# A change to a kernel

A Trainium2 kernel in raw Bass. Each change is traced through the code before it is run; then its result is given, and at the end why.

## The inputs

From the reference program:

~~~python
D_MODEL = 1024
BATCH = 1
SEQ = 512
DEPTH = 1
CHUNK = 64
RWKV_HEADS = 16
RWKV_HEAD_DIM = 64
RWKV_DIM = RWKV_HEADS * RWKV_HEAD_DIM
DECAY_LORA = 64
ICL_LORA = 64
GATE_LORA = 128
RWKV_COLS = 3 * RWKV_DIM + DECAY_LORA + ICL_LORA + GATE_LORA
RWKV_SPLITS = (RWKV_DIM, 2 * RWKV_DIM, 3 * RWKV_DIM, 3 * RWKV_DIM + DECAY_LORA, 3 * RWKV_DIM + DECAY_LORA + ICL_LORA)
GN_EPS = 64e-5
ATT_HQ = 16
ATT_HKV = 4
ATT_GROUP = ATT_HQ // ATT_HKV
ATT_DH = 64
WINDOW = 128
WINDOW_CHUNKS = WINDOW // CHUNK
Q_COLS = ATT_HQ * ATT_DH
KV_COLS = ATT_HKV * ATT_DH
QKV_COLS = Q_COLS + 2 * KV_COLS
N_BRANCH = 2
GATE_COLS = N_BRANCH * D_MODEL
IN_COLS = RWKV_COLS + QKV_COLS + GATE_COLS
D_FF = 2816
CONV_WIDTH = 3
RMS_EPS = 1e-6
NEG_INF = -1e30
kernel_name = 'hybrid_rwkv7_swa_sink_convffn'
_drawn_inputs = setup_inputs
def setup_inputs(seed: int = 0) -> dict:
    key = jax.random.key(seed)
    ks = jax.random.split(key, 32)
    f32 = jnp.float32
    L = DEPTH
    def nrm(k, shape, scale):
        return jax.random.normal(k, shape, f32) * scale
    return {
        'x': nrm(ks[0], (BATCH, SEQ, D_MODEL), 1.0),
        'norm1_g': 1.0 + nrm(ks[1], (L, D_MODEL), 0.05),
        'w_in': nrm(ks[2], (L, D_MODEL, IN_COLS), D_MODEL ** -0.5),
        'rwkv_mu': jax.random.uniform(ks[3], (L, RWKV_COLS), f32),
        'w0': jax.random.uniform(ks[4], (L, RWKV_DIM), f32, -6.0, 0.0),
        'w2': nrm(ks[5], (L, DECAY_LORA, RWKV_DIM), 0.1),
        'a0': nrm(ks[6], (L, RWKV_DIM), 0.5),
        'a2': nrm(ks[7], (L, ICL_LORA, RWKV_DIM), ICL_LORA ** -0.5),
        'g2': nrm(ks[8], (L, GATE_LORA, RWKV_DIM), GATE_LORA ** -0.5),
        'k_k': 0.85 + nrm(ks[9], (L, RWKV_DIM), 0.05),
        'k_a': 1.0 + nrm(ks[10], (L, RWKV_DIM), 0.05),
        'r_k': nrm(ks[11], (L, RWKV_HEADS, RWKV_HEAD_DIM), 0.1),
        'lnx_w': 1.0 + nrm(ks[12], (L, RWKV_DIM), 0.05),
        'lnx_b': nrm(ks[13], (L, RWKV_DIM), 0.02),
        'b_qkv': nrm(ks[14], (L, QKV_COLS), 0.02),
        'attn_sink': nrm(ks[15], (L, ATT_HQ), 1.0),
        'gate_b': nrm(ks[16], (L, GATE_COLS), 0.1),
        'w_proj_a': nrm(ks[17], (L, RWKV_DIM, D_MODEL), RWKV_DIM ** -0.5),
        'w_proj_b': nrm(ks[18], (L, Q_COLS, D_MODEL), Q_COLS ** -0.5),
        'w_out': nrm(ks[19], (L, D_MODEL, D_MODEL), D_MODEL ** -0.5),
        'norm2_g': 1.0 + nrm(ks[20], (L, D_MODEL), 0.05),
        'w_up': nrm(ks[21], (L, D_MODEL, 2 * D_FF), D_MODEL ** -0.5),
        'conv_w': nrm(ks[22], (L, CONV_WIDTH, 2 * D_FF), CONV_WIDTH ** -0.5),
        'conv_b': nrm(ks[23], (L, 2 * D_FF), 0.02),
        'w_down': nrm(ks[24], (L, D_FF, D_MODEL), D_FF ** -0.5),
        'normf_g': 1.0 + nrm(ks[25], (D_MODEL,), 0.05),
    }
def setup_inputs(seed=0):
    import zlib
    import numpy as np
    out = dict(_drawn_inputs(seed))
    spreads = {}
    factors = {'w2': 4.484,
     'k_k': 4.216,
     'k_a': 3.26,
     'lnx_w': 3.757,
     'lnx_b': 8.0,
     'b_qkv': 4.393,
     'attn_sink': 8.0,
     'gate_b': 4.425,
     'conv_b': 4.033}
    for name, (base, spread) in spreads.items():
        noise = np.random.default_rng([zlib.crc32(name.encode()), seed]).standard_normal(out[name].shape)
        drawn = base * np.exp(spread * noise) if base else spread * noise
        out[name] = __import__('jax').numpy.asarray(drawn.astype(out[name].dtype))
    for name, factor in factors.items():
        out[name] = (out[name] * factor).astype(out[name].dtype)
    return out
~~~

## The kernel

This version passes the check below. Parts that the changes do not touch are left out, as marked.

~~~python
from contextlib import ExitStack, contextmanager
import numpy as np
import concourse.bass as bass
from concourse import mybir
F32 = mybir.dt.float32
F32R = mybir.dt.float32r
F16 = mybir.dt.float16
U32 = mybir.dt.uint32
ALU = mybir.AluOpType
ACT = mybir.ActivationFunctionType
AX = mybir.AxisListType.X
P = 128
T = 512
D = 1024
# ... lines 15 to 17 left out
HD = 64
PAIRS = 8
DFF = 2816
FT = DFF // P
RW = 3328
QKV = 1536
AC = 64
# ... lines 25 to 27 left out
NEG = -1e30
# ... lines 29 to 32 left out
DOWN_K = (8, 8, FT - 16)
PARAMS, N_PAR = {}, 0
for _name, _n in (("g1", 8), ("gn2", 8), ("mu", 26), ("w0", 8), ("a0", 8), ("kk", 8), ("ka", 8),
                  ("rk", 8), ("lw", 8), ("lb", 8), ("bq", 12), ("bg", 16),
                  ("cw0", 2 * FT), ("cw1", 2 * FT), ("cw2", 2 * FT), ("cb", 2 * FT)):
    PARAMS[_name] = (N_PAR, _n)
# ... lines 39 to 42 left out
        self.eng, self.sem, self.base, self.k = eng, sem, 0, 0
# ... lines 44 to 55 left out
def build(nc, x, norm1_g, w_in, rwkv_mu, w0, w2, a0, a2, g2, k_k, k_a, r_k, lnx_w, lnx_b,
          b_qkv, attn_sink, gate_b, w_proj_a, w_proj_b, w_out, norm2_g, w_up, conv_w,
          conv_b, w_down, normf_g, out):
    with ExitStack() as ctx:
        def sb(name, shape, dt=F32):
            return ctx.enter_context(nc.sbuf_tensor(name, shape, dt))
        def sem(name):
            return ctx.enter_context(nc.semaphore(name))
# ... lines 64 to 72 left out
        notfirst = sb("notfirst", [P, AC * 9])
        par = sb("par", [P, N_PAR])
        col = {name: par[:, o:o + n] for name, (o, n) in PARAMS.items()}
# ... lines 76 to 79 left out
        sink = sb("sink", [P, 8])
        lora = sb("lora", [P, D])
        g2s = sb("g2s", [P, D])
        lora_w_in = sb("lora_w_in", [P, T])
        lora_a_in = sb("lora_a_in", [P, T])
# ... lines 85 to 94 left out
        K = 1024
        def size(shape, dt):
            return (int(np.prod(shape[1:])) * (2 if dt == F16 else 4) + 31) // 32 * 32
        def at(off, name, shape, dt=F32):
# ... lines 99 to 108 left out
        XHL, ZR, QR, KVR = 0, 32 * K, 80 * K, 96 * K
        WR = KVR + 2 * 2 * (T + AC) * 4
# ... lines 111 to 114 left out
        kb = at(KVR, "kb", [P, 2, AC + T])
        vb = at(KVR + 2 * (T + AC) * 4, "vb", [P, 2, AC + T])
        xt = at(ZR, "xt", [P, NT, D])
        junk = at(QR, "junk", [P, D])
        rows = at(QR + 4 * K, "rows", [P, 3, P])
# ... lines 120 to 122 left out
        qc = take("qc", [P, KT, AC])
        kc = take("kc", [P, 2, 2, P])
        vc = take("vc", [P, 2, P])
        vtok = take("vtok", [P, 2, 4, HD])
# ... lines 127 to 139 left out
        vp = take("vp", [P, NT, 4, HD])
        e = take("e", [P, NT, C + 1])
        vfix = take("vfix", [P, T])
# ... lines 143 to 160 left out
        up = take("up", [P, 4, HD])
        zp = take("zp", [P, 4, HD])
# ... lines 163 to 177 left out
        gs = at(KVR + 28 * K + 8 * K, "gs", [P, 2, 2, T])
        ta = at(KVR + 8 * K, "ta", [P, 2, T])
        xblk = at(KVR + 12 * K, "xblk", [P, 2, NT, P])
        hh = at(ZR, "hh", [P, FT, T], F32R)
        hl = at(ZR + 2 * K * FT, "hl", [P, FT, T], F32R)
        X1 = ZR + 4 * K * FT
        x1 = at(X1, "x1", [P, KT, T])
        sq1 = at(X1 + 16 * K, "sq1", [P, 2, T])
        rs1 = at(X1 + 20 * K, "rs1", [P, T])
        ot = at(X1 + 16 * K, "ot", [P, 2, T])
        junk2 = at(X1 + 23 * K, "junk2", [P, NT, P])
        ysums = at(X1 + 22 * K, "ysums", [P, NT, KT])
        xnh = at(XHL, "xnh", [P, KT, T], F32R)
        xnl = at(XHL + 16 * K, "xnl", [P, KT, T], F32R)
        cg = at(X1 + 22 * K, "cg", [P, T])
        cv = at(X1 + 24 * K, "cv", [P, T])
        gf = at(X1 + 26 * K, "gf", [P, D])
        yt = at(XHL, "yt", [P, NT, D])
        gates = nc.dram_tensor("gates_scratch", (16, P, T), F32, kind="Internal").ap()
        ps = [ctx.enter_context(nc.psum_tensor(f"ps{b}", [P, T], F32)) for b in range(8)]
        loaded = [sem(f"loaded{b}") for b in range(RAW)]
        w_hi = sem("w_hi")
        w_lo = sem("w_lo")
        slot_done = sem("slot_done")
        ps_free = sem("ps_free")
        half_read = sem("half_read")
        consts = sem("consts")
        pool_chain = sem("pool_chain")
# ... lines 206 to 211 stand in the diff
        par_ready = sem("par_ready")
        x_sq = sem("x_sq")
        x_scaled = sem("x_scaled")
        x_t = sem("x_t")
        xh_ready = sem("xh_ready")
        xl_ready = sem("xl_ready")
        gst_free = [sem(f"gst_free{b}") for b in range(2)]
        gate_stored = [sem(f"gate_stored{b}") for b in range(2)]
        gate_in = [sem(f"gate_in{b}") for b in range(2)]
        gate_ready = sem("gate_ready")
        win_in = sem("win_in")
        scores_ps = sem("scores_ps")
        vwin_in = sem("vwin_in")
        vtok_ps = sem("vtok_ps")
        vtok_ready = sem("vtok_ready")
        sc_ready = sem("sc_ready")
        exp_done = sem("exp_done")
        probs_ready = sem("probs_ready")
        pt_ps = sem("pt_ps")
        pt_ready = sem("pt_ready")
        o_ps = sem("o_ps")
        o_done = sem("o_done")
        lora_copied = sem("lora_copied")
        g2_copied = sem("g2_copied")
        pair_done = sem("pair_done")
        lora_ps = sem("lora_ps")
        sq_ready = sem("sq_ready")
# ... lines 239 to 320 left out
        w_pb_v = w_proj_b[0].rearrange("(h k p) c -> h p k c", h=2, p=HD)
        w_q_v = w_in[0, :, RW:RW + D].rearrange("(k p) (h t c) -> h p k t c", p=P, h=2, c=HD)
        w_k_v = w_in[0, :, RW + D:RW + QKV].rearrange("(k p) (b h t c) -> b h p k t c", p=P, b=2,
                                                      h=2, c=HD)
        x_v = x[0].rearrange("(j p) c -> p j c", p=P)
        out_v = out[0].rearrange("(j p) c -> p j c", p=P)
        def flat(ap):
            return ap.rearrange("p a b -> p (a b)")
        def load_values(n, b):
            return (n - b) * 8 + 32
        block = ctx.enter_context(nc.Block())
        @block.sync
        def _(sp):
            def load(n, b, pieces, reuse=True):
                if reuse:
                    sp.wait_ge(w_lo, n - 3)
                for dst, src in pieces:
                    sp.dma_start(dst, src).then_inc(loaded[b], 16)
            def by_k(b, src, kn=KT):
                h = kn // 2
                return [(raw[:, b, 0:h, :], src[:, 0:h]), (raw[:, b, h:kn, :], src[:, h:kn])]
            def by_col(b, lo, hi):
                return [(raw[:, b, :, 0:HD], lo), (raw[:, b, :, HD:P], hi)]
            for j in range(NT):
                sp.dma_start(xt[:, j, :], x_v[:, j, :]).then_inc(x_in[j], 16)
            for n in range(2):
                load(n, n, by_k(n, w_in_v[:, :, 3 * D + n * P:3 * D + (n + 1) * P]), reuse=False)
            o = PARAMS["bq"][0]
            bq, bk = b_qkv[0][0:D], b_qkv[0][D:QKV]
            bqv = bq.rearrange("(h t d) -> h t d", h=2, d=HD)
            bkv = bk.rearrange("(b h t d) -> b h t d", b=2, h=2, d=HD)
            for h in range(2):
                dst = rows[:, 0, h * HD:(h + 1) * HD]
# ... lines 354 to 365 stand in the diff
                     reuse=n >= RAW)
            for u in range(4):
                b = (2 + u) % RAW
                kv, g = divmod(u, 2)
                load(N_QKV + 8 + u, b, by_col(b, w_k_v[kv][0][:, :, g, :], w_k_v[kv][1][:, :, g, :]))
            with sp.Fori(0, 6) as i:
                for u in range(4):
                    b = (2 + u) % RAW
                    load(i * 4 + N_RKV + u, b, by_k(b, w_in_v[:, :, bass.ts(i * 4 + u, P)]))
            with sp.Fori(0, 4) as i:
                for u in range(4):
                    b = (2 + u) % RAW
                    load(i * 4 + N_GATE + u, b,
                         by_k(b, w_in_v[:, :, RW + QKV:][:, :, bass.ts(i * 4 + u, P)]))
            with sp.Fori(0, 4) as i:
                for u in range(4):
                    b = (2 + u) % RAW
                    cols = bass.ts(i * 2 + u // 2, P)
                    if u % 2 == 0:
                        pieces = by_k(b, w_pa_v[:, :, cols])
                    else:
                        pieces = [(raw[0:HD, b], w_pb_v[0][:, :, cols]),
                                  (raw[HD:P, b], w_pb_v[1][:, :, cols])]
                    load(i * 4 + N_PROJ + u, b, pieces)
            with sp.Fori(0, 2) as i:
                for u in range(4):
                    b = (2 + u) % RAW
                    load(i * 4 + N_OUT + u, b, by_k(b, w_out_v[:, :, bass.ts(i * 4 + u, P)]))
            with sp.Fori(0, FT // 2) as i:
                for u in range(4):
                    b = (2 + u) % RAW
                    src = w_up_v[:, :, (u % 2) * DFF:][:, :, bass.ts(i * 2 + u // 2, P)]
                    load(i * 4 + N_UP + u, b, by_k(b, src))
            with sp.Fori(0, 2) as i:
                for u in range(12):
                    b = (2 + u) % RAW
                    m, s = divmod(u, 3)
                    src = w_down_v[:, 8 * s:8 * s + DOWN_K[s], bass.ts(i * 4 + m, P)]
                    load(i * 12 + N_DOWN + u, b, by_k(b, src, DOWN_K[s]))
            for n in range(N_END, N_END + 2):
                load(n, n % RAW, by_k(n % RAW, w_down_v[:, 0:2, 0:P], 2))
            for j in range(NT):
                sp.wait_ge(out_ready[j % 2], j // 2 + 1)
                sp.dma_start(out_v[:, j, :], yt[:, j, :]).then_inc(stored, 16)
            sp.wait_ge(stored, 16 * NT)
        @block.gpsimd
        def _(pool):
            chain = Chain(pool, pool_chain)
            def diagonal(t, value):
                chain(pool.memset(t[:, :], 0.0))
                chain(pool.affine_select(out=t[:, :], in_=t[:, :], compare_op=ALU.not_equal,
                                         fill=value, base=0, pattern=[[-1, P]],
                                         channel_multiplier=1))
# ... lines 419 to 424 stand in the diff
            chain(pool.memset(ones[:, :], 1.0))
            for t, value in ((headones, 1.0), (headmean, 1.0 / HD)):
                chain(pool.memset(t[:, :], 0.0))
                for h in range(2):
                    chain(pool.memset(t[h * HD:(h + 1) * HD, h * HD:(h + 1) * HD], value))
            chain(pool.memset(causal[:, :], 1.0))
            for o, op in ((0, ALU.is_gt), (C, ALU.is_ge)):
                chain(pool.affine_select(out=causal[:, o:o + C], in_=causal[:, o:o + C],
                                         compare_op=op, fill=0.0, base=0, pattern=[[1, C]],
                                         channel_multiplier=-1))
            chain(pool.memset(level_mask[:, :, :], 0.0))
            for lv in range(LEVELS):
                m = 1 << lv
                view = level_mask[:, lv, :].rearrange("p (a b c) -> p a b c", b=2, c=m)[:, :, 0, :]
                chain(pool.memset(view, 1.0))
                n = P // (2 * m)
                chain(pool.affine_select(out=view, in_=view, compare_op=ALU.is_ge, fill=0.0,
                                         base=-m, pattern=[[-2 * m, n], [0, m]],
                                         channel_multiplier=1))
                chain(pool.affine_select(out=view, in_=view, compare_op=ALU.is_ge, fill=0.0,
                                         base=2 * m - 1, pattern=[[2 * m, n], [0, m]],
# ... lines 446 to 470 stand in the diff
                pool.wait_ge(ps_free, i * 2 + N_GATE + u + 1)
                pool.dma_start(gates[i * 2 + u], gst[:, u, :]).then_inc(gate_stored[u], 16)
            def gate_out_done(i, u):
                pool.wait_ge(gate_stored[u], i * 16 + 16)
                pool.sem_inc(gst_free[u], 1)
            with pool.Fori(0, 7) as i:
                for u in range(2):
                    gate_out(i, u)
                    gate_out_done(i, u)
            gate_out(7, 0)
            def copies(p):
                pool.tensor_copy(lorap[:, :], lora[:, bass.ts(p, P)]).then_inc(lora_copied, 1)
            def gate_copy(p):
                pool.tensor_copy(g2p[:, :], g2s[:, bass.ts(p, P)]).then_inc(g2_copied, 1)
            def remainder(p):
                pool.wait_ge(n1_ready, p + 1)
                pool.tensor_tensor(n2[:, :, :, :], gb[:, :, :, 0:C], n1[:, :, :, :], ALU.subtract)\
                    .then_inc(n2_ready, 1)
            def to_chunk_end(n):
                k_p = z[:, bass.ds(n + 8, 1), :].rearrange("p a t -> p (a t)")
                pool.wait_ge(kmod_ready, n + 1)
                pool.tensor_tensor(k_p, z[:, bass.ds(n, 1), :].rearrange("p a t -> p (a t)"),
                                   kmod[:, :], ALU.mult).then_inc(rk_product, 1)
                pool.wait_ge(exps_ready, n + 1)
                pool.tensor_tensor(t0[:, :].rearrange("p (j t) -> p j t", t=C),
                                   ei[:, :].rearrange("p (j t) -> p j t", t=C),
                                   e[:, :, C:C + 1].to_broadcast([P, NT, C]), ALU.mult)\
# ... lines 498 to 503 left out
            pool.wait_ge(misc_in, 16 * 11)
# ... lines 505 to 507 left out
            chain(pool.memset(bp[HD:P, 0, :], 0.0))
            chain(pool.memset(bp[0:HD, 1, :], 0.0))
            chain(pool.memset(kp[HD:P, 0, :], 0.0))
            chain(pool.memset(kp[0:HD, 1, :], 0.0))
# ... lines 512 to 517 left out
            pool.memset(zp[:, 1:3, :], 0.0).then_inc(consts, 1)
# ... lines 519 to 535 left out
            pool.wait_ge(pair_done, PAIRS)
            def gates_back(m, b):
                pool.dma_start(gl[:, b, 0, :], gates[m]).then_inc(gate_in[b], 16)
                pool.dma_start(gl[:, b, 1, :], gates[m + 8]).then_inc(gate_in[b], 16)
            for m in range(2):
                gates_back(m, m)
            with pool.Fori(0, 3) as i:
                for u in range(2):
                    pool.wait_ge(mix_ready, i * 2 + u + 1)
                    gates_back(i * 2 + 2 + u, u)
            for m in range(2):
                pool.dma_start(xblk[:, m], x_v[:, :, bass.ts(m, P)]).then_inc(xblk_in[m], 16)
            with pool.Fori(0, 3) as i:
                for u in range(2):
                    pool.wait_ge(slot_done, i * 2 + N_OUT + u + 1)
                    pool.dma_start(xblk[:, u], x_v[:, :, bass.ts(i * 2 + 2 + u, P)])\
                        .then_inc(xblk_in[u], 16)
            pool.dma_start(gf[:, :], normf_g.rearrange("(o n) -> o n", o=1).to_broadcast([P, D]))\
                .then_inc(gf_in, 16)
            pool.wait_ge(gf_in, 16)
        @block.scalar
        def _(act):
            chain = Chain(act, act_chain)
            def split(n, b, hb, first=False):
                act.wait_ge(loaded[b], load_values(n, b))
                if not first:
                    act.wait_ge(slot_done, n - 1)
                act.activation(flat(whi[:, hb]), flat(raw[:, b]), ACT.Copy).then_inc(w_hi, 1)
# ... lines 564 to 572 stand in the diff
            act.wait_ge(consts, 1)
            for j in range(NT):
                act.wait_ge(x_in[j], 16)
                chain(act.activation(junk[:, :], xt[:, j, :], ACT.Square,
                                     accum_out=stat[:, j:j + 1]))
            act.activation(stat[:, 4:8], stat[:, 0:4], ACT.Sqrt, scale=1.0 / D,
                           bias=eps_col[:, 0:1]).then_inc(x_sq, 1)
            act.wait_ge(par_t, 1)
            act.activation(par[:, :], ps[7][:, 0:N_PAR], ACT.Copy).then_inc(par_ready, 1)
            act.wait_ge(par_ready, 1)
            split(0, 0, 0, first=True)
            split(1, 1, 1, first=True)
            for k in range(KT):
                act.wait_ge(x_t, k + 1)
                act.activation(xh[:, k, :], ps[2 + k % 4][:, :], ACT.Copy,
                               scale=col["g1"][:, k:k + 1]).then_inc(xh_ready, 1)
            def keep(dst, n, bank, mt):
                act.wait_ge(slot_done, n + 1)
                act.activation(dst, ps[bank][:, :], ACT.Copy, scale=omu[:, mt:mt + 1] if
                               isinstance(mt, int) else omu[:, bass.ds(mt, 1)]).then_inc(half_read, 1)
            act.wait_ge(consts, 2)
            act.wait_ge(par_ready, 2)
            split(2, 2, 0)
            keep(mixed[:, 0, :], 0, 0, 24)
            split(3, 3, 1)
            keep(mixed[:, 1, :], 1, 1, 25)
            act.wait_ge(ps_free, 2)
            act.activation(lora_w_in[0:HD, :], mixed[0:HD, 0, :], ACT.Tanh)
            act.activation(lora_a_in[HD:P, :], mixed[HD:P, 0, :], ACT.Copy)
            act.activation(lora_g_in[:, :], mixed[:, 1, :], ACT.Sigmoid)
            def biased(dst, n, bank, func, bias):
                act.wait_ge(slot_done, n + 1)
                act.activation(dst, ps[bank][:, :], func, bias=bias).then_inc(ps_free, 1)
            oq = PARAMS["bq"][0]
            act.wait_ge(ps_free, N_QKV)
            with act.Fori(0, 2) as i:
                for u in range(4):
                    n, m = i * 4 + N_QKV + u, i * 4 + u
                    split(n + 2, u % RAW, u % 2)
                    biased(q[:, bass.ds(m, 1), :], n, u % 2, ACT.Identity,
                           par[:, bass.ds(m + oq, 1)])
            for u in range(4):
                n = N_QKV + 8 + u
                split(n + 2, u % RAW, u % 2)
                biased((kb, vb)[u // 2][:, u % 2, AC:], n, u % 2, ACT.Identity,
                       par[:, oq + 8 + u:oq + 9 + u])
            def window(c):
                act.activation(qc[:, :, :], q[:, :, bass.ds(c * AC, AC)], ACT.Copy,
                               scale=HD ** -0.5)
                act.activation(kc[0:HD, :, 0, :], kb[0:HD, :, bass.ds(c * AC, P)], ACT.Copy)
                act.activation(kc[HD:P, :, 1, :], kb[HD:P, :, bass.ds(c * AC, P)], ACT.Copy)\
                    .then_inc(win_in, 1)
            def values(c):
                act.activation(vc[:, :, :], vb[:, :, bass.ds(c * AC, P)], ACT.Copy)\
                    .then_inc(vwin_in, 1)
            def values_back(c):
                act.wait_ge(vtok_ps, c + 1)
                act.activation(vtok[:, :, 0:4:3, :],
                               ps[4][:, 0:2 * P].rearrange("p (g h v) -> p g h v", g=2, h=2),
                               ACT.Copy).then_inc(vtok_ready, 1)
# ... lines 633 to 638 left out
            def rkv(i, u):
                n, m = i * 4 + N_RKV + u, i * 4 + u
                split(n + 2, u % RAW, u % 2)
                keep(z[:, m:m + 1, :] if isinstance(m, int) else z[:, bass.ds(m, 1), :], n, u % 2, m)
# ... lines 643 to 657 left out
            def attend(i, c, w, follow=2):
                def gate_tile(u):
                    n = i * 4 + N_GATE + 2 * w + u
                    act.wait_ge(gst_free[u], c + 1)
                    biased(gst[:, u, :], n, u, ACT.Identity,
                           par[:, bass.ds(i * 4 + og + 2 * w + u, 1)])
                if follow == 0:
                    table(ACT.Sqrt)
                act.wait_ge(pt_ps, c + 1)
                for g in range(2):
                    act.activation(flat(pt[:, 4 * g:4 * g + 4, :]), ps[5 + g][:, :], ACT.Copy)\
                        .then_inc(pt_ready, 1)
                if follow > 0:
                    exponentials(c + 1)
                split(i * 4 + N_GATE + 2 * w + 2, 2 * w, 0)
                gate_tile(0)
                if follow > 1:
                    window(c + 2)
                if follow > 0:
                    values_back(c + 1)
                if follow > 1:
                    values(c + 2)
                split(i * 4 + N_GATE + 2 * w + 3, 2 * w + 1, 1)
                gate_tile(1)
            og = PARAMS["bg"][0]
            with act.Fori(0, 3) as i:
                for w in range(2):
                    attend(i, i * 2 + w, w)
# ... lines 686 to 694 stand in the diff
            def key_norm_back(n):
                act.wait_ge(kn_ps, n + 1)
                act.activation(kqn[:, :], ps[6][:, :], ACT.Copy).then_inc(kqn_ready, 1)
            def decay_tanh(n):
                act.wait_ge(lora_ps, n * 2 + 1)
                act.activation(t0[:, :], ps[5][:, :], ACT.Tanh, scale=0.5,
                               bias=whalf[:, bass.ds(n, 1)]).then_inc(tanh_ready, 1)
            def rate_tanh(n):
                act.wait_ge(lora_ps, n * 2 + 2)
                act.activation(t1[:, :], ps[7][:, :], ACT.Tanh, scale=0.5,
                               bias=ahalf[:, bass.ds(n, 1)]).then_inc(tanh_ready, 1)
            def exponentials_of(n, par2):
                act.wait_ge(rel_ready, n + 1)
                cum = wcum[:, :].rearrange("p (j t) -> p j t", t=C)
                act.activation(e[:, :, 1:C + 1], t0[:, :].rearrange("p (j t) -> p j t", t=C), ACT.Exp)
                act.activation(e[:, :, 0:1], cum[:, :, C // 2 - 1:C // 2], ACT.Exp, scale=-1.0)
                act.activation(em[:, par2, :].unsqueeze(2), cum[:, :, C // 2 - 1:C // 2], ACT.Exp)
                act.activation(dtot[:, par2, :].unsqueeze(2), cum[:, :, C - 1:C], ACT.Exp)
                act.activation(ei[:, :], t0[:, :], ACT.Exp, scale=-1.0).then_inc(exps_ready, 1)
                table(ACT.Sqrt)
            def norm_head(d):
                act.wait_ge(out_ps, d + 1)
                act.activation(ysb[:, :], ps[6][:, :], ACT.Copy).then_inc(y_copied, 1)
            def norm_square(d):
                act.wait_ge(yc_ready, d + 1)
                act.activation(ysq[:, :], ysb[:, :], ACT.Square).then_inc(ysq_ready, 1)
            def deviation(d):
                act.wait_ge(var_ps, d + 1)
                act.activation(ystd[:, :], ps[4][:, 0:2 * NT], ACT.Sqrt, bias=eps_col[:, 1:2])\
                    .then_inc(std_ready, 1)
            def copies(n, d):
# ... lines 726 to 728 left out
                act.activation(n1[:, :, :, :], gb[:, :, :, 0:C], ACT.Copy).then_inc(n1_ready, 1)
# ... lines 730 to 732 left out
                act.activation(flat(btok), ps[0][:, :], ACT.Copy).then_inc(tok_ready, 1)
                act.activation(flat(ktok), ps[1][:, :], ACT.Copy).then_inc(tok_ready, 1)
            def group(t, g):
                return t[:, 2 * g:2 * g + 2].rearrange("p j h t -> p (j h t)")
            def invert(n, par2, d, following=True):
                def transposed(lv):
                    for g in range(2):
                        act.wait_ge(x_ps, n * (2 * LEVELS) + (2 * lv + g + 1))
                        act.activation(group(xx, g), ps[2 * g + 1][:, :], ACT.Copy)\
                            .then_inc(x_ready, 1)
                for lv in range(LEVELS):
                    if lv:
                        transposed(lv - 1)
                        act.wait_ge(y_ps, n * (2 * LEVELS - 2) + (2 * lv - 1))
                        act.activation(group(yy, 0), ps[0][:, :], ACT.Copy).then_inc(y_ready[0], 1)
# ... lines 748 to 752 left out
                    if lv == 2:
                        act.wait_ge(rk_product, n + 1)
                        act.activation(z[:, bass.ds(n + 8, 1), :], z[:, bass.ds(n + 8, 1), :],
                                       ACT.Copy, scale=pcol("rk", n)).then_inc(rk_ready, 1)
# ... lines 757 to 761 left out
                for g in range(2):
                    act.wait_ge(r_ps, n * 2 + g + 1)
                    act.activation(v1[:, 2 * g:2 * g + 2].rearrange("p j h t -> p (j h t)"),
                                   ps[2 * g][:, :], ACT.Copy).then_inc(r_ready, 1)
# ... lines 766 to 768 left out
            def pcol(name, n):
                return par[:, bass.ds(n + PARAMS[name][0], 1)]
# ... lines 771 to 789 left out
            def hi_part(dst, src, i):
                act.activation(flat(dst[:, 2 * i:2 * i + 2]), flat(src[:, 2 * i:2 * i + 2]),
                               ACT.Copy).then_inc(yh_ready, 1)
# ... lines 793 to 803 left out
            with act.Fori(0, 4) as i:
                for u in range(4):
# ... lines 806 to 811 left out
                    if u % 2:
                        act.wait_ge(mix_ready, m + 1)
                        act.activation(mh[:, bass.ds(m, 1), :], ta[:, u // 2, :], ACT.Copy)\
                            .then_inc(mh_ready, 1)
            with act.Fori(0, 2) as i:
                for u in range(4):
# ... lines 818 to 824 left out
                    act.activation(x1[:, bass.ds(m, 1), :], ps[u % 2][:, :], ACT.Copy)\
# ... lines 826 to 831 left out
            for k in range(KT):
                act.wait_ge(xs_ready, k + 1)
                act.activation(xnh[:, k, :], sq1[:, k % 2, :], ACT.Copy,
                               scale=col["gn2"][:, k:k + 1]).then_inc(xnh_ready, 1)
            with act.Fori(0, FT // 2) as i:
                for u in range(4):
# ... lines 838 to 840 left out
                    c, half = (cg, cv)[u % 2], (u % 2) * FT
                    act.activation(c[:, :], ps[u % 2][:, :], ACT.Identity,
                                   scale=par[:, bass.ds(j + (PARAMS["cw2"][0] + half), 1)],
                                   bias=par[:, bass.ds(j + (PARAMS["cb"][0] + half), 1)])\
# ... lines 845 to 848 left out
                    else:
                        act.wait_ge(h_ready, j + 1)
                        act.activation(hh[:, bass.ds(j, 1), :], cv[:, :], ACT.Copy)\
# ... lines 852 to 872 left out
            for j in (1, 3):
                act.activation(yt[:, j, :], yt[:, j, :], ACT.Copy, scale=stat[:, 8 + j:9 + j])\
                    .then_inc(out_ready[1], 1)
        @block.vector
        def _(dve):
# ... lines 878 to 882 left out
            def lo_part(dst, src, hi, s, k):
                dve.tensor_tensor(dst, src, hi.bitcast(F32), ALU.subtract).then_inc(s, k)
# ... lines 885 to 890 left out
            dve.tensor_scalar(whalf[:, :], col["w0"], 0.5, None, ALU.mult)
            dve.tensor_scalar(ahalf[:, :], col["a0"], 0.5, None, ALU.mult)
# ... lines 893 to 901 left out
            om = PARAMS["mu"][0]
            def shift(dst, n, bank, mt):
                dve.wait_ge(half_read, n + 1 if isinstance(n, int) and n < 2 else n - (N_RKV - 2) + 1)
                dve.scalar_tensor_tensor(dst[:, 1:T], ps[bank][:, 0:T - 1],
                                         par[:, bass.ds(mt + om, 1)], dst[:, 1:T], ALU.mult,
# ... lines 907 to 914 left out
            def maxima(c):
                mask = notfirst[:, bass.ds(c * AC, P)].unsqueeze(1).to_broadcast([P, 4, P])
# ... lines 917 to 923 left out
                chain(dve.tensor_tensor(mx[:, :], mx[:, :], sink[:, :], ALU.max))
                dve.tensor_scalar(nmx[:, :], mx[:, :], -1.0, None, ALU.mult)
                dve.tensor_tensor(es[:, :], sink[:, :], mx[:, :], ALU.subtract)\
                    .then_inc(sc_ready, 1)
            def normalise(c):
# ... lines 929 to 931 left out
                dve.tensor_tensor(sc[:, :, :], sc[:, :, :],
                                  den[:, :].unsqueeze(2).to_broadcast([P, 8, P]), ALU.mult)\
                    .then_inc(probs_ready, 1)
            def rkv(i, u):
                n, m = i * 4 + N_RKV + u, i * 4 + u
                split(n + 2, u % RAW, u % 2)
                dst = z[:, m:m + 1, :] if isinstance(m, int) else z[:, bass.ds(m, 1), :]
                shift(dst.rearrange("p a t -> p (a t)"), n, u % 2, m)
            dve.wait_ge(ps_free, N_RKV)
            dve.wait_ge(misc_in, 16 * 11)
# ... lines 942 to 950 left out
            def attend(i, c, w, last=False):
# ... lines 952 to 955 left out
                dve.tensor_copy(q[:, :, bass.ds(c * AC, AC)],
                                ps[7][:, :].rearrange("p (t s) -> p t s", s=AC))\
# ... lines 958 to 966 left out
            def pcol(name, n):
                return par[:, bass.ds(n + PARAMS[name][0], 1)]
            def tile(n):
                return z[:, bass.ds(n, 1), :].rearrange("p a t -> p (a t)")
            def chunks(t):
                return t.rearrange("p (j t) -> p j t", t=C)
            def decays(n):
# ... lines 974 to 977 left out
                dve.tensor_tensor(chunks(t0[:, :]), chunks(wcum[:, :]),
                                  chunks(wcum[:, :])[:, :, C // 2 - 1:C // 2].to_broadcast(
                                      [P, NT, C]), ALU.subtract).then_inc(rel_ready, 1)
            def prepare(n, par2):
                r_p, k_p = tile(n), tile(n + 8)
                def key():
                    dve.wait_ge(kqn_ready, n + 1)
                    dve.scalar_tensor_tensor(kkn[:, :], k_p, pcol("kk", n), kqn[:, :], ALU.mult,
# ... lines 986 to 989 left out
                def factor():
                    chain(dve.tensor_scalar(t2[:, :], t1[:, :], 1.0, pcol("ka", n), ALU.subtract,
# ... lines 992 to 997 left out
                def a_tilde():
                    dve.wait_ge(exps_ready, n + 1)
                    if isinstance(n, int) and n == 0:
                        dve.wait_ge(consts, 3)
# ... lines 1002 to 1009 left out
                def padded(dst, src, h, last=False):
                    def piece():
                        hs = slice(h * HD, (h + 1) * HD)
                        ins = dve.tensor_tensor(dst[hs, h, :], src[hs, :], ei[hs, :], ALU.mult)
# ... lines 1014 to 1019 left out
            def value_tokens(n):
                dve.wait_ge(tok_ps, n + 1)
                dve.tensor_copy(vp[:, :, 0:4:3, :],
                                ps[2][:, :].rearrange("p (j h v) -> p j h v", h=2, v=HD))\
                    .then_inc(vp_ready, 1)
            def spread(dst, src):
                return dve.tensor_copy(dst[:, :].rearrange("p (u v) -> p u v", v=HD),
                                       src[:, :].unsqueeze(2).to_broadcast([P, 2 * NT, HD]))
# ... lines 1028 to 1036 left out
            def masked(n, f):
                dst = (gb, gk)[f // 4][:, f % 4]
                dve.wait_ge(g_ps, n * 8 + f + 1)
                dve.memset(carrier[:, f:f + 1], 0.0)
                dve.copy_predicated(dst, causal[:, :].bitcast(U32).unsqueeze(1)
                                    .to_broadcast([P, 2, 2 * C]),
# ... lines 1043 to 1051 left out
            def scaled_output(d):
                dve.wait_ge(rstd_ps, d + 1)
                chain(dve.scalar_tensor_tensor(ysb[:, :], ysb[:, :], pcol("lw", d), ps[4][:, :],
                                               ALU.mult, ALU.mult))
            def with_bonus(d):
                chain(dve.scalar_tensor_tensor(ysb[:, :], ysb[:, :], pcol("lb", d), tile(d + 8),
# ... lines 1058 to 1061 left out
            def invert(n, d, following=True):
                for lv in range(LEVELS):
                    for g in range(2):
                        dve.wait_ge(v_ps, n * (2 * LEVELS) + (2 * lv + g + 1))
                        mask = level_mask[:, lv, :].unsqueeze(1).to_broadcast([P, 4, C])
# ... lines 1067 to 1069 left out
                    if lv == 0:
                        for g in range(2):
# ... lines 1072 to 1074 left out
                            dve.tensor_tensor(yg, vg, ident16[:, :].unsqueeze(1).to_broadcast(
# ... lines 1076 to 1145 left out
            def y_lo(t, i):
                dst, src, hi = ((yal, z, yah), (ybl, q, ybh))[t]
                dve.wait_ge(yh_ready, 4 * t + i + 1)
                lo_part(flat(dst[:, 2 * i:2 * i + 2]), flat(src[:, 2 * i:2 * i + 2]),
# ... lines 1150 to 1161 left out
            with dve.Fori(0, 4) as i:
                for u in range(4):
# ... lines 1164 to 1170 left out
                    else:
# ... lines 1172 to 1177 left out
                        lo_part(ml[:, bass.ds(m, 1), :], ta[:, u // 2, :].unsqueeze(1),
                                mh[:, bass.ds(m, 1), :], ml_ready, 1)
# ... lines 1180 to 1192 left out
            dve.tensor_copy(rs1[:, :].rearrange("p (j c) -> p j c", c=P),
                            stat[:, 4:8].unsqueeze(2).to_broadcast([P, NT, P]))\
# ... lines 1195 to 1209 left out
            with chain.loop(FT // 2, 4) as i:
                for u in range(4):
                    n, j = i * 4 + N_UP + u, i * 2 + u // 2
                    split(n + 2, u % RAW, u % 2)
                    c, half = (cg, cv)[u % 2], (u % 2) * FT
                    dve.wait_ge(half_read, n - (N_UP - 26) + 1)
                    chain(dve.scalar_tensor_tensor(
                        c[:, 1:T], ps[u % 2][:, 0:T - 1],
                        par[:, bass.ds(j + (PARAMS["cw1"][0] + half), 1)], c[:, 1:T],
                        ALU.mult, ALU.add))
                    dve.scalar_tensor_tensor(
                        c[:, 2:T], ps[u % 2][:, 0:T - 2],
                        par[:, bass.ds(j + (PARAMS["cw0"][0] + half), 1)], c[:, 2:T],
                        ALU.mult, ALU.add).then_inc(ps_free, 1)
                    if u % 2:
# ... lines 1225 to 1229 left out
                        dve.tensor_tensor(hl[:, bass.ds(j, 1), :], cv[:, :],
                                          hh[:, bass.ds(j, 1), :].bitcast(F32),
                                          ALU.subtract).then_inc(hl_ready, 1)
            dve.wait_ge(gf_in, 16)
            def gained(t, b):
                dve.wait_ge(y_sq, t + 1)
                cols = bass.ds(t * P, P)
                ins = dve.tensor_tensor(yt[:, :, cols],
                                        ps[2 + b][:, :].rearrange("p (j c) -> p j c", c=P),
                                        gf[:, cols].unsqueeze(1).to_broadcast([P, NT, P]),
                                        ALU.mult)
                ins.then_inc(y_gained, 1)
            with dve.Fori(0, 2) as i:
                for u in range(12):
# ... lines 1244 to 1248 left out
                    if u % 3 == 2:
                        m = i * 4 + u // 3
                        xm = x1[:, bass.ds(m, 1), :]
# ... lines 1252 to 1254 left out
                            .then_inc(ps_free, 1)
                split(i * 12 + N_DOWN + 13, 3, 1)
                gained(i * 4 + 3, 1)
            dve.wait_ge(y_sq, KT)
            dve.tensor_reduce(stat[:, 0:4], ysums[:, :, :], AX, ALU.add).then_inc(ysum_ready, 1)
            dve.wait_ge(y_rms, 1)
            dve.reciprocal(stat[:, 8:12], stat[:, 4:8]).then_inc(ysum_ready, 1)
            dve.wait_ge(ysum_ready, 2)
            dve.wait_ge(y_gained, KT)
            for j in (0, 2):
                dve.tensor_scalar(yt[:, j, :], yt[:, j, :], stat[:, 8 + j:9 + j], None, ALU.mult)\
                    .then_inc(out_ready[0], 1)
        @block.tensor
        def _(pe):
            def product(n, hb, bank, hi, lo, kn=KT, first=True, last=True, tile_n=None,
                        before_last=None, ready=None):
                pe.wait_ge(w_lo, n + 1)
                if first and tile_n is not None:
                    pe.wait_ge(ps_free, tile_n - 1)
                for k in range(kn):
                    if ready:
                        ready(k)
                    pe.matmul(ps[bank][:, :], whi[:, hb, k, :], hi(k), start=first and k == 0,
                              stop=False)
                    pe.matmul(ps[bank][:, :], whi[:, hb, k, :], lo(k), start=False, stop=False)
                    if k == kn - 1 and before_last:
                        before_last()
                    ins = pe.matmul(ps[bank][:, :], wlo[:, hb, k, :], hi(k), start=False,
# ... lines 1283 to 1289 stand in the diff
                o += n
            ins.then_inc(par_t, 1)
            pe.wait_ge(x_scaled, NT)
            for k in range(KT):
                if k >= 4:
                    pe.wait_ge(xl_ready, k - 3)
                for j in range(NT):
                    ins = pe.transpose(ps[2 + k % 4][:, j * P:(j + 1) * P],
                                       xt[:, j, k * P:(k + 1) * P], ident[:, :])
                ins.then_inc(x_t, 1)
            def xs(t):
                return lambda k: t[:, k, :]
            for n in range(2):
                product(n, n % 2, n % 2, xs(xh), xs(xl),
                        ready=(lambda k: pe.wait_ge(xl_ready, k + 1)) if n == 0 else None)
            def tiles(i, n0):
                for u in range(4):
                    n = i * 4 + n0 + u
                    product(n, u % 2, u % 2, xs(xh), xs(xl), tile_n=n)
                    if isinstance(n, int) and n == N_RKV:
                        attention_scores(0)
                        values(0)
            def attention_scores(c):
                pe.wait_ge(win_in, c + 1)
                for g in range(2):
                    for ii in range(2):
                        t = 4 * g + 2 * ii
                        ins = pe.matmul(ps[2 + g][:, ii * 2 * P:(ii + 1) * 2 * P],
                                        flat(qc[:, t:t + 2, :]), flat(kc[:, g, :, :]),
# ... lines 1319 to 1330 left out
            def attend(i, c, w, last=False):
# ... lines 1332 to 1341 left out
                for u in range(8):
                    if u % 4 == 0:
                        pe.wait_ge(pt_ready, c * 2 + u // 4 + 1)
                    g, ii, half = u // 4, (u // 2) % 2, u % 2
                    t = 4 * g + 2 * ii
                    ins = pe.matmul(ps[7][:, t * AC:(t + 2) * AC],
                                    flat(vtok[:, g, 2 * half:2 * half + 2, :]), pt[:, u, :],
                                    start=half == 0, stop=half == 1)
# ... lines 1350 to 1360 left out
            def decay_lora(n):
                pe.wait_ge(lora_copied, n + 1)
                pe.matmul(ps[5][:, :], lorap[:, :], lora_w_in[:, :], start=True, stop=True)\
                    .then_inc(lora_ps, 1)
            def rate_lora(n):
                pe.matmul(ps[7][:, :], lorap[:, :], lora_a_in[:, :], start=True, stop=True)\
                    .then_inc(lora_ps, 1)
            def by_token(bank, src, heads):
                for j in range(NT):
                    ins = pe.matmul(ps[bank][:, 2 * j:2 * j + 2], src[:, j * C:(j + 1) * C],
                                    heads[:, 0:P:HD], start=True, stop=True)
                return ins
            def turned(bank, src):
                for j in range(NT):
                    ins = pe.transpose(ps[bank][:, j * P:(j + 1) * P], src[:, j * P:(j + 1) * P],
# ... lines 1376 to 1390 left out
            def bonus(d):
                pe.wait_ge(rk_ready, d + 1)
                pe.matmul(ps[5][:, :], headones[:, :],
                          z[:, bass.ds(d + 8, 1), :].rearrange("p a t -> p (a t)"), start=True,
# ... lines 1395 to 1402 left out
            def scores(n, par2, d):
                pe.wait_ge(ops_ready, n + 1)
                for f in range(8):
                    src, j = (bp, kp)[f // 4], f % 4
# ... lines 1407 to 1410 left out
                    for h in range(2):
                        ins = pe.matmul(ps[f % 4][:, h * 2 * C:(h + 1) * 2 * C],
                                        src[:, h, j * C:(j + 1) * C], ar[:, par2, j, :],
# ... lines 1414 to 1419 left out
                for b, src in ((0, t2), (1, t0), (2, vfix)):
                    ins = turned(b, src)
# ... lines 1422 to 1594 left out
            with pe.Fori(0, 2) as i:
                for u in range(12):
                    n = i * 12 + N_DOWN + u
                    m, s = divmod(u, 3)
# ... lines 1599 to 1606 left out
_INS = ["x", "norm1_g", "w_in", "rwkv_mu", "w0", "w2", "a0", "a2", "g2", "k_k", "k_a", "r_k",
        "lnx_w", "lnx_b", "b_qkv", "attn_sink", "gate_b", "w_proj_a", "w_proj_b", "w_out",
        "norm2_g", "w_up", "conv_w", "conv_b", "w_down", "normf_g"]
# ... lines 1610 to 1622 left out
~~~

## The check

Each version is built for the chip and then run in the instruction-level simulator with its race detector on. The run must end, and the outputs must be finite and agree with the reference within bounds. A version can fail by a data race, a semaphore race, a deadlock, NaN or inf, wrong values, a read of memory that it has not written, or a refusal by the build. The simulator fills memory that was never written with NaN and refuses most reads of bytes that still belong to an earlier tile. The race detector takes semaphore waits and drains, with what follows from them, as order. Queue order serves between TensorE's matmuls and transposes, except in the row-tile case below; on another engine it does not order a compute instruction's write after an earlier compute instruction's read, whatever the distance. It also counts as data races, when nothing orders them, two engines on one PSUM bank and 32-partition quadrant, reads included; two matmuls from different row tiles of one tiling mode into one bank and quadrant; and two Pool instructions in which different Q7 cores both read or both write the same 16 partitions, the cores being counted from each operand's start partition. A wait on an engine's compute instruction covers its earlier compute instructions. Most reads of SBUF or PSUM bytes last written under another tensor's name are refused, padding included.

## Change 1, to the kernel above

~~~diff
--- before.py
+++ after.py
@@ -206,6 +206,7 @@
         act_chain = sem("act_chain")
         dve_chain = sem("dve_chain")
         rows_in = sem("rows_in")
+        rows_in_pool = sem("rows_in_pool")
         misc_in = sem("misc_in")
         x_in = [sem(f"x_in{j}") for j in range(NT)]
         par_t = sem("par_t")
@@ -354,12 +355,6 @@
                 sp.dma_start(dst[o:o + 8], bqv[h]).then_inc(rows_in, 16)
                 sp.dma_start(dst[o + 8:o + 10], bkv[0][h]).then_inc(rows_in, 16)
                 sp.dma_start(dst[o + 10:o + 12], bkv[1][h]).then_inc(rows_in, 16)
-            for i in range(3):
-                src = conv_w[0][i].rearrange("(n p) -> n p", p=P)
-                dst = rows[(i % 2) * 44:(i % 2) * 44 + 44, 1 + i // 2, :]
-                sp.dma_start(dst, src).then_inc(rows_in, 16)
-            sp.dma_start(rows[44:88, 2, :], conv_b[0].rearrange("(n p) -> n p", p=P))\
-                .then_inc(rows_in, 16)
             for t in range(8):
                 n = N_QKV + t
                 load(n, n % RAW, by_col(n % RAW, w_q_v[0][:, :, t, :], w_q_v[1][:, :, t, :]),
@@ -419,6 +414,37 @@
             diagonal(ident, 1.0)
             pool.wait_ge(pool_chain, chain.k)
             pool.memset(eps_col[:, 0:1], 1e-6).then_inc(consts, 1)
+            for name, src in (("ka", k_a[0]), ("rk", r_k[0].rearrange("h d -> (h d)")),
+                              ("lw", lnx_w[0]), ("lb", lnx_b[0])):
+                o, n = PARAMS[name]
+                pool.dma_start(rows[o:o + n, 0, :], src.rearrange("(n p) -> n p", p=P))\
+                    .then_inc(rows_in_pool, 16)
+            for i in range(3):
+                src = conv_w[0][i].rearrange("(n p) -> n p", p=P)
+                dst = rows[(i % 2) * 44:(i % 2) * 44 + 44, 1 + i // 2, :]
+                pool.dma_start(dst, src).then_inc(rows_in_pool, 16)
+            pool.dma_start(rows[44:88, 2, :], conv_b[0].rearrange("(n p) -> n p", p=P))\
+                .then_inc(rows_in_pool, 16)
+            chain(pool.memset(notfirst[:, :], 0.0))
+            chain(pool.memset(notfirst[:, 0:AC], NEG))
+            chain(pool.memset(lora_w_in[HD:P, :], 0.0))
+            chain(pool.memset(lora_a_in[0:HD, :], 0.0))
+            chain(pool.memset(kb[:, :, 0:AC], 0.0))
+            chain(pool.memset(vb[:, :, 0:AC], 0.0))
+            chain(pool.memset(kc[0:HD, :, 1, :], 0.0))
+            chain(pool.memset(vtok[:, :, 1:3, :], 0.0))
+            pool.memset(kc[HD:P, :, 0, :], 0.0).then_inc(consts, 1)
+            pool.dma_start(lora[0:HD, :], w2[0]).then_inc(misc_in, 16)
+            pool.dma_start(lora[HD:P, :], a2[0]).then_inc(misc_in, 16)
+            pool.dma_start(g2s[:, :], g2[0]).then_inc(misc_in, 16)
+            sv = attn_sink[0].rearrange("(half g ii b) -> b g ii half", half=2, g=2, ii=2)
+            for b in range(2):
+                for u in range(4):
+                    g, ii = divmod(u, 2)
+                    src = sv[b][g][ii:ii + 1].to_broadcast([HD, 2])
+                    pool.dma_start(sink[b * HD:(b + 1) * HD, 2 * u:2 * u + 2], src,
+                                   allow_slow_non_contiguous=True).then_inc(misc_in, 16)
+            pool.wait_ge(consts, 2)
             diagonal(ident16, 1.0)
             diagonal(nident16, -1.0)
             chain(pool.memset(eps_col[:, 1:2], 64e-5))
@@ -446,25 +472,6 @@
                                          channel_multiplier=-1))
             chain(pool.memset(notstart[:, :], 1.0))
             chain(pool.memset(notstart[:, :].rearrange("p (j t) -> p j t", t=C)[:, :, 0:1], 0.0))
-            chain(pool.memset(notfirst[:, :], 0.0))
-            chain(pool.memset(notfirst[:, 0:AC], NEG))
-            chain(pool.memset(lora_w_in[HD:P, :], 0.0))
-            chain(pool.memset(lora_a_in[0:HD, :], 0.0))
-            chain(pool.memset(kb[:, :, 0:AC], 0.0))
-            chain(pool.memset(vb[:, :, 0:AC], 0.0))
-            chain(pool.memset(kc[0:HD, :, 1, :], 0.0))
-            chain(pool.memset(vtok[:, :, 1:3, :], 0.0))
-            pool.memset(kc[HD:P, :, 0, :], 0.0).then_inc(consts, 1)
-            pool.dma_start(lora[0:HD, :], w2[0]).then_inc(misc_in, 16)
-            pool.dma_start(lora[HD:P, :], a2[0]).then_inc(misc_in, 16)
-            pool.dma_start(g2s[:, :], g2[0]).then_inc(misc_in, 16)
-            sv = attn_sink[0].rearrange("(half g ii b) -> b g ii half", half=2, g=2, ii=2)
-            for b in range(2):
-                for u in range(4):
-                    g, ii = divmod(u, 2)
-                    src = sv[b][g][ii:ii + 1].to_broadcast([HD, 2])
-                    pool.dma_start(sink[b * HD:(b + 1) * HD, 2 * u:2 * u + 2], src,
-                                   allow_slow_non_contiguous=True).then_inc(misc_in, 16)
             for u in range(2):
                 pool.sem_inc(gst_free[u], 1)
             def gate_out(i, u):
@@ -564,9 +571,7 @@
             def table(func):
                 act.activation(spare[:, :], eps_col[:, 0:1], func)
             for name, src in (("g1", norm1_g[0]), ("gn2", norm2_g[0]), ("mu", rwkv_mu[0]),
-                              ("w0", w0[0]), ("a0", a0[0]), ("kk", k_k[0]), ("ka", k_a[0]),
-                              ("rk", r_k[0].rearrange("h d -> (h d)")), ("lw", lnx_w[0]),
-                              ("lb", lnx_b[0]), ("bg", gate_b[0])):
+                              ("w0", w0[0]), ("a0", a0[0]), ("kk", k_k[0]), ("bg", gate_b[0])):
                 o, n = PARAMS[name]
                 act.dma_start(rows[o:o + n, 0, :], src.rearrange("(n p) -> n p", p=P))\
                     .then_inc(rows_in, 16)
@@ -686,9 +691,9 @@
             attend(3, 6, 0, follow=1)
             attend(3, 7, 1, follow=0)
             def key_square(n):
-                act.activation(vfix[:, :], z[:, bass.ds(n + 16, 1), :], ACT.Copy)
                 act.activation(t2[:, :], z[:, bass.ds(n + 8, 1), :], ACT.Square,
                                scale=pcol("kk", n)).then_inc(sq_ready, 1)
+                act.activation(vfix[:, :], z[:, bass.ds(n + 16, 1), :], ACT.Copy)
             def key_norm(n):
                 act.wait_ge(ss_ps, n + 1)
                 act.activation(knorm[:, :], ps[6][:, 0:2 * NT], ACT.Sqrt).then_inc(norm_ready, 1)
@@ -1283,7 +1288,8 @@
                                     stop=last and k == kn - 1)
                 ins.then_inc(slot_done, 1)
             pe.wait_ge(consts, 1)
-            pe.wait_ge(rows_in, 16 * 21)
+            pe.wait_ge(rows_in, 16 * 13)
+            pe.wait_ge(rows_in_pool, 16 * 8)
             o = 0
             for i, n in enumerate(PAR_ROWS):
                 ins = pe.transpose(ps[7][:, o:o + n], rows[0:n, i, :], ident[0:n, 0:n])
~~~

### Trace

1. Hunks in diff order.
 - New semaphore `rows_in_pool`.
 - SP loses four DMAs into `rows`: three `conv_w` rows and `conv_b`.
 - Pool, right after the `eps_col[:, 0:1]` memset, gains eight `rows` DMAs (ka, rk, lw, lb, three conv_w, conv_b). It also gains the moved block: nine memsets ending in `consts` +1, eleven `misc_in` DMAs and a new `pool.wait_ge(consts, 2)`.
 - The same memsets and DMAs leave their old place after `notstart`.
 - ACT issues seven parameter DMAs instead of eleven.
 - ACT `key_square` swaps the `vfix` copy with the Square into `t2`, so `sq_ready` is raised before the copy.
 - PE waits `rows_in` 16*13 and `rows_in_pool` 16*8 instead of `rows_in` 16*21.

2. Do the counts add up? On `rows_in`, SP issues three DMAs for each of h = 0, 1, which is 6. ACT issues g1, gn2, mu, w0, a0, kk and bg, which is 7. The sum is 13, so the wait is 208. On `rows_in_pool`, four named DMAs plus three conv_w plus conv_b make 8, so the wait is 128. The old total was 6 + 4 + 11 = 21. Both waits ask for the full count of their semaphore, so partial completions of several DMAs cannot meet them early, which is the hazard that the Trainium skill's DMA page gives for shared semaphores. No semaphore race and no starvation follows here.

3. Do the destinations still hold the right bytes? Offsets: g1 0, gn2 8, mu 16, w0 42, a0 50, kk 58, ka 66, rk 74, lw 82, lb 90, bq 98, bg 110, ending at 126. Pool writes `rows[66:98, 0]`, ACT writes 0:66 and 110:126, and SP writes 98:110. The conv rows go to slots 1 and 2: i=0 to `rows[0:44, 1]`, i=1 to `rows[44:88, 1]`, i=2 to `rows[0:44, 2]`, and conv_b to `rows[44:88, 2]`. All pieces are disjoint and every row that was written before is written again.

4. Is a plain DMA from Pool legal here? Source and destination are both F32, with no transpose and no cast, and the inner run is 128 contiguous elements. Pool already issues such loads (`lora`, `g2s`).

5. Can these DMAs clash with users of the same SBUF bytes? `rows` starts at `QR + 4 * K` and holds 1.5 KiB per partition. `junk`, [P, 1024] F32, ends exactly at `QR + 4 * K`, so the ACT Squares do not touch it. If the `q` array lies in QR, its first ACT write follows `act.wait_ge(par_t, 1)`. PE raises `par_t` after both row waits, so that write is ordered behind all the row DMAs as well as behind the transposes.

6. Can Pool stall on its own new wait? `consts` reaches 1 from `eps_col`, then 2 from `pool.memset(kc[HD:P, :, 0, :], 0.0).then_inc(consts, 1)`, which stands before `pool.wait_ge(consts, 2)`. The eight row DMAs carry no wait. The third increment, from `zp`, is far behind. The wait therefore ends, with only one possible set of increments.

7. Neighbours on Pool. `eps_col` (start partition 0) is now followed by `notfirst` (start partition 0), so each Q7 core meets its own partitions. Inside the block the order is unchanged from the old one, the step from `vtok` to `kc[HD:P]` included. The last memset starts at partition 64, so counted from the operand start another core serves those 16 partitions than in the next full-height `ident16` memset. The new wait stands between the two, so they are ordered. At the old place `notstart` is now followed by `sem_inc` and DMA work.

8. `consts` 2 formerly came after `ident16`, `nident16`, `eps_col[:, 1:2]`, `ones`, `headones`, `headmean`, `causal`, `level_mask` and `notstart`. Now it comes before all of them. Does a reader lose its order? ACT's `act.wait_ge(consts, 2)` is followed by `lora_w_in`, `lora_a_in`, `kb`, `vb`, `kc` and `vtok`, all still covered.

9. The late constants, one by one. `causal` is read in `masked`, and `ident16` and `level_mask` in `invert`, after DVE `a_tilde` waits `consts` 3 for pair 0. That increment is on a Pool memset after all of these, and a wait on it covers the earlier Pool instructions. `eps_col[:, 1:2]` is read in `deviation`, after outputs that rest on those scores.

10. `headones` is the earliest suspect, since the pair phase reads it on PE in the key norm, behind `sq_ready`. ACT reaches `key_square` after `attend`, where each gate tile waits `gst_free[u]`. Pool increments that after the constant block, and `headones` comes several chained instructions before it. So ACT's `sq_ready` carries that order to PE. `notstart`, last in the block, feeds the decay step by its name; its reader lines are left out. Decay input passes `lora_copied`, raised by a Pool `tensor_copy` after `notstart`, then `lora_ps` and `tanh_ready`. Uses of `ones` and `headmean` are in left-out lines; the printed lines show no early one.

11. Do the moved early memsets have readers at risk? `notfirst` is read in DVE `maxima`, after `dve.wait_ge(ps_free, N_RKV)`. Those counts include ACT work placed behind `consts` 2. `sink` and `lora` rest on `misc_in`, still 3 + 8 = 11 DMAs against `16 * 11`.

12. Now the `key_square` swap. Does anyone read `vfix` on the strength of `sq_ready` alone? The raise no longer covers the copy. The printed reader is PE's transpose list `((0, t2), (1, t0), (2, vfix))`. Its `t0` for pair n is Pool's product in `to_chunk_end`, issued after `pool.wait_ge(exps_ready, n + 1)`. ACT raises `exps_ready` in `exponentials_of(n)`, which should lie behind `key_square(n)` on the queue. A wait on that covers the copy. The exact PE wait and ACT's call order are in left-out lines.

13. Could the two swapped instructions disturb each other, or something before or after? Square reads `z[n+8]` and writes `t2`; the copy reads `z[n+16]` and writes `vfix`. They share no bytes. Neither has a wait inside `key_square`, so the waits ahead that guard the previous pair's `vfix` and `t2` readers guard both still. The printed next ACT writes (`knorm`, `kqn`, `t0`, `t1`) touch neither `z[n+16]` nor `vfix`.

14. Values are unchanged: the same parameters reach the same rows, and each tile gets the same copy and square. No SBUF is added and one semaphore is.

15. Weighing: no fault follows from the printed lines. The riskiest new access is PE's read of `vfix`, now written after `sq_ready`; `pool.wait_ge(exps_ready, n + 1)` before the `t0` product closes it. Next is the earlier `consts` 2, closed by `gst_free`, `lora_copied` and `consts` 3. The forecast is a pass, with the left-out lines as the remaining doubt.

Verdict before the run: it passes the check (chance of passing: 86 in 100).

### Result

The version passed the check.

## Why change 1 passed

A near version failed with a data race:

~~~text
RaceCondition: Serialization hazard (Pool instruction with Q7 core 0 writing SBUF partitions 64-79 then Pool instruction with Q7 core 4 writing SBUF partitions 64-79): the earlier instruction is Pool instruction #25 and engine Pool is only synchronized with Pool instructions through #24 when the current instruction issues; two Q7 cores both reading, or both writing, the same 16 SBUF partitions at the same time can corrupt data and hang the Pool engine (seen on trn2 hardware). Make the Pool engine wait for the earlier instruction's completion before it issues the current one.
Earlier instruction:
[cut]
~~~

From that version to this one:

~~~diff
--- before.py
+++ after.py
@@ -445,4 +445,5 @@
                     pool.dma_start(sink[b * HD:(b + 1) * HD, 2 * u:2 * u + 2], src,
                                    allow_slow_non_contiguous=True).then_inc(misc_in, 16)
+            pool.wait_ge(consts, 2)
             diagonal(ident16, 1.0)
             diagonal(nident16, -1.0)
~~~

The memsets of the moved Pool block end with `pool.memset(kc[HD:P, :, 0, :], 0.0).then_inc(consts, 1)`, whose operand starts at partition 64. Q7 cores are counted from that start, so core 0 writes partitions 64-79. The next Pool compute instruction is now the memset inside `diagonal(ident16, 1.0)`, which starts at partition 0 and gives 64-79 to core 4. The `kc` memset is not passed to `chain`, and the DMAs between do not wait for it.

The only differing line is `pool.wait_ge(consts, 2)`. It holds Pool until that memset has completed. Without it the run stopped on core 0 and then core 4 writing 64-79, with Pool synchronized only through #24. The printed part of the message names no tensors; #25 fits the `kc` memset, whose increment is the one that the added wait needs, and the later one fits the `ident16` memset. The rule comes from the check and the message. The Trainium skill's GPSIMD page adds that consecutive Pool instructions are no barrier between cores.

In the old place the `kc` memset was followed by DMAs and `sem_inc`, then `pool.wait_ge(ps_free, i * 2 + N_GATE + u + 1)`. That count rests on ACT work behind `act.wait_ge(consts, 2)`, so later Pool compute was ordered.

The row counts also hold: 13 DMAs on `rows_in` and 8 on `rows_in_pool`.

The trace in hindsight. The forecast was right. Step 7 decided it: it found the start-64 memset beside the full-height `ident16` memset and closed the pair with the new wait, as the near version's run confirms. Step 15 ranked the `vfix` read as riskiest and left that pair out of its closing list. Recounted: 6 + 7 = 13, 4 + 3 + 1 = 8, old total 21, offsets ending at 126. Step 7 took the `vtok` to `kc[HD:P]` pair as unchanged, with the body of `Chain` left out. Steps 10 and 12 rested partly on left-out lines: the readers of `notstart`, `ones` and `headmean`, and PE's wait before reading `vfix`. The pass settles those doubts for the simulator; no chip run is shown.

To carry over. When Pool memsets are moved, compare the start partitions of each newly adjacent pair of Pool compute instructions, and where they differ on shared partitions look for a wait on the earlier one's completion, since DMAs issued between them are not that wait.
